# A change to a kernel

A Trainium2 kernel in Tile for eight cores. Each change is traced through the code before it is run; then its result is given, and at the end why.

## The inputs

From the reference program:

~~~python
D_MODEL = 2048
BATCH = 1
SEQ = 256
DEPTH = 1
POOL_WINDOWS = (2, 4, 8, 16)
POOL_GROUPS = 4
POOL_GROUP_DIM = D_MODEL // 16
POOL_WIDTH = POOL_GROUPS * POOL_GROUP_DIM
SB_HEAD_DIM = 128
SB_HEADS = D_MODEL // 256
SB_WIDTH = SB_HEADS * SB_HEAD_DIM
SB_BLOCK = 128
GLA_HEADS = 4
GLA_DK = D_MODEL // 16
GLA_DV = D_MODEL // 16
GLA_KEY_WIDTH = GLA_HEADS * GLA_DK
GLA_WIDTH = GLA_HEADS * GLA_DV
GLA_RANK = 16
GLA_TAU = 16.0
GLA_CHUNK = 64
N_BRANCH = 3
D_FF = ((8 * D_MODEL // 3 + 255) // 256) * 256
RMS_EPS = 1e-6
IN_WIDTHS = (POOL_WIDTH, SB_WIDTH, SB_WIDTH, SB_WIDTH,
             GLA_KEY_WIDTH, GLA_KEY_WIDTH, GLA_WIDTH, GLA_WIDTH, GLA_RANK,
             N_BRANCH * D_MODEL)
IN_COLS = POOL_WIDTH + 3 * SB_WIDTH + 2 * GLA_KEY_WIDTH + 2 * GLA_WIDTH + GLA_RANK + N_BRANCH * D_MODEL
kernel_name = "hybrid_pool_stickbreak_gla_gated"
_first_inputs = setup_float32
_narrow_inputs = setup_float32
~~~

The reference program's inputs, by name, type and shape, before any split over the cores:

~~~text
x: bfloat16 [1, 256, 2048]
c: bfloat16 [1, 2048]
w_ada: bfloat16 [1, 2048, 12288]
b_ada: bfloat16 [1, 12288]
g_norm1: bfloat16 [1, 2048]
w_in: bfloat16 [1, 2048, 11792]
w_pool: bfloat16 [1, 4, 128, 128]
pool_scale: bfloat16 [1, 4, 128]
sb_q_gain: bfloat16 [1, 128]
sb_k_gain: bfloat16 [1, 128]
gla_w_a2: bfloat16 [1, 16, 512]
gla_b_a2: bfloat16 [1, 512]
gla_out_gain: bfloat16 [1, 128]
w_br_pool: bfloat16 [1, 512, 2048]
w_br_sb: bfloat16 [1, 1024, 2048]
w_br_gla: bfloat16 [1, 512, 2048]
w_out: bfloat16 [1, 2048, 2048]
g_norm2: bfloat16 [1, 2048]
w_ff_gate: bfloat16 [1, 2048, 5632]
w_ff_up: bfloat16 [1, 2048, 5632]
w_ff_down: bfloat16 [1, 5632, 2048]
~~~

## The kernel

This version passes the check below. Parts that the changes do not touch are left out, as marked.

~~~python
import numpy as np
import ml_dtypes
from concourse import mybir, bass
BF = mybir.dt.bfloat16
F32 = mybir.dt.float32
U8 = mybir.dt.uint8
AF = mybir.ActivationFunctionType
OP = mybir.AluOpType
P = 128
D = 2048
KT = 16
FF = 704
EPS = 1e-6
LEVELS = (64, 32, 16, 8, 4, 2, 1)
RSP = float(P ** -0.5)
def input_shard_spec():
    return {}
def _consts():
    j = np.arange(P)[:, None]
    i = np.arange(P)[None, :]
    lower = (j > i).astype(np.uint8)
    upper = (j <= i).astype(np.uint8)
# ... lines 23 to 28 left out
    cst = np.concatenate([lower] + sums + [upper] + masks + [j == i], 1).astype(np.uint8)
# ... lines 30 to 41 left out
def kernel(tc, ins, outs):
# ... lines 43 to 48 left out
    par_d = nc.inline_tensor(par_np, name="par_tab")
    eye_d = nc.inline_tensor(np.eye(P, dtype=np.uint8), name="eye_tab")
    pid = nc.sync.partition_id()
    par = pid % 2
    pg = pid // 2
    vpid = nc.vector.partition_id()
    w_in = ins["w_in"][0]
    w_ada = ins["w_ada"][0]
    x = ins["x"][0]
    last = []
    def after(a, b):
        tc.add_manual_dep(a.ins, b.ins.name,
                          mybir.DependencyInfo(mybir.DependencyClass.Sync, mybir.DependencyReason.DATA), reason="order")
    def wload(dst, src, depth=3, gate=None):
        i_ = nc.sync.dma_start(out=dst, in_=src)
        if gate is not None:
            after(i_, gate)
        elif len(last) >= depth:
            after(i_, last[-depth])
        last.append(i_)
        return i_
    def kload(dst, src, parts=2, gate=None):
        v = src.rearrange("(k p) c -> p k c", p=P)
        n = dst.shape[1] // parts
        for h in range(parts):
            wload(dst[:, h * n:(h + 1) * n, :], v[:, h * n:(h + 1) * n, :], gate=gate if h == 0 else None)
    with tc.sbuf_pool(name="w", bufs=1) as wp, tc.sbuf_pool(name="s", bufs=1) as sp, \
            tc.psum_pool(name="ps", bufs=8) as pp:
        def ps(name, shape=None, dt=F32):
            return pp.tile(shape or [P, 512], dt, name=name, tag="p", bufs=8)
        def w8(name, n=256):
            return wp.tile([P, KT, n], BF, name=name, tag="w8", bufs=8)
        stg = sp.tile([P, P], BF, name="stg")
        nc.vector.memset(stg[:], 0.0)
        eye8 = sp.tile([P, P], U8, name="eye8")
        spid = nc.scalar.partition_id()
        nc.scalar.dma_start(out=eye8[:], in_=eye_d[:, :])
        nc.scalar.dma_start(out=stg[0:16, :], in_=ins["c"][0].rearrange("(k i) -> k i", i=P))
        bada = ins["b_ada"][0].rearrange("(j r c i) -> j r c i", j=6, r=8, c=2)
        nc.scalar.dma_start(out=stg[16:28, :], in_=bada[:, bass.ds(spid, 1)].rearrange("j r c i -> j (r c) i"))
        nc.scalar.dma_start(out=stg[28:30, :], in_=ins["g_norm1"][0, bass.ds(spid * 256, 256)].rearrange("(c i) -> c i", i=P))
        nc.scalar.dma_start(out=stg[30:32, :], in_=ins["g_norm2"][0, bass.ds(spid * 256, 256)].rearrange("(c i) -> c i", i=P))
        gpid = nc.gpsimd.partition_id()
        nc.gpsimd.dma_start(out=stg[32:33, :], in_=ins["sb_q_gain"][:, :])
        nc.gpsimd.dma_start(out=stg[33:34, :], in_=ins["sb_k_gain"][:, :])
        nc.gpsimd.dma_start(out=stg[34:35, :], in_=ins["pool_scale"][0, bass.ds(gpid // 2, 1), :])
        nc.gpsimd.dma_start(out=stg[35:36, :], in_=ins["gla_out_gain"][:, :])
        wa_own = sp.tile([P, 2, 16], BF, name="wa_own")
        nc.scalar.dma_start(out=wa_own[:], in_=w_in[bass.ds(spid * 256, 256), 5632:5648].rearrange("(c p) a -> p c a", p=P))
        xt = []
        for t in range(2):
            xt_ = sp.tile([P, D], BF, name=f"x{t}", tag=f"e{t}")
            wload(xt_[:], x[t * P:(t + 1) * P, :])
            xt.append(xt_)
        wada = {}
        def load_ada(j):
            wada[j] = w8(f"wada{j}")
            kload(wada[j][:], w_ada[:, bass.ds(pid * 256 + j * D, 256)])
        load_ada(1)
        load_ada(0)
        mod = sp.tile([P, 12], F32, name="mod")
        m1f = sp.tile([P, 20], F32, name="m1")
        m1 = m1f[:].bitcast(BF)
        m1rf = sp.tile([P, 8, 20], F32, name="m1r")
        m1r = m1rf[:].bitcast(BF)
        vs = sp.tile([P, 256], BF, name="vs")
        vr = sp.tile([P, 8, 256], BF, name="vr")
        ys = [sp.tile([P, 256], BF, name=f"ys{i}") for i in range(2)]
        yr = [sp.tile([P, 8, 256], BF, name=f"yr{i}") for i in range(2)]
        ms = [sp.tile([P, 2, P], BF, name=f"ms{t}") for t in range(2)]
        mr = [sp.tile([P, 8, 2, P], BF, name=f"mr{t}") for t in range(2)]
        XW = (130, 129)
        xsf = [sp.tile([P, XW[t]], F32, name=f"xs{t}") for t in range(2)]
        xs = [b[:].bitcast(BF) for b in xsf]
        xrf = [sp.tile([P, 8, XW[t]], F32, name=f"xr{t}") for t in range(2)]
        xr = [b[:].bitcast(BF) for b in xrf]
        os_ = [sp.tile([P, 256], BF, name=f"os{t}") for t in range(2)]
# ... lines 126 to 128 left out
        def load_blk(name, off, width=P):
            if width == 256:
                wblk[name] = w8(name)
                kload(wblk[name][:], w_in[:, bass.ds(off, width)])
            else:
                wblk[name] = wp.tile([P, KT, width], BF, name=f"w_{name}", tag="w4", bufs=6)
                kload(wblk[name][:], w_in[:, bass.ds(off, width)])
        wA = wp.tile([P, KT, 144], BF, name="wA")
        kload(wA[:, :, 0:P], w_in[:, bass.ds(pg * 128 + par * 1024 + 3584, P)])
        cst8 = sp.tile([P, 17 * P], U8, name="cst8")
        sb8 = sp.tile([P, 384], U8, name="sb8")
        pmat = sp.tile([P, 384], BF, name="pmat")
        parc = sp.tile([P, 2], F32, name="parc")
        wa2 = sp.tile([16, P], BF, name="wa2")
        ba2 = sp.tile([1, P], BF, name="ba2")
        wpool = sp.tile([P, P], BF, name="wpool")
        wload(cst8[:], cst_d[:, :])
        nc.sync.dma_start(out=wa2[:], in_=ins["gla_w_a2"][0][:, bass.ds(pg * 128, 128)])
        nc.sync.dma_start(out=ba2[:], in_=ins["gla_b_a2"][:, bass.ds(pg * 128, 128)])
        load_blk("B", pg * 128 + (1 - par) * 4096)
        nc.sync.dma_start(out=sb8[:], in_=sb_d[:, :])
        nc.sync.dma_start(out=wpool[:], in_=ins["w_pool"][0][bass.ds(pg, 1)].rearrange("g c d -> (g c) d"))
        load_blk("Q", pid * 128 + 512)
        nc.sync.dma_start(out=pmat[:], in_=pool_d[bass.ds(pg, 1)].rearrange("g s t -> (g s) t"))
        nc.sync.dma_start(out=parc[:], in_=par_d[bass.ds(pid, 1)].rearrange("g s t -> (g s) t"))
        load_blk("K", pid * 128 + 1536)
        load_blk("V", pid * 128 + 2560)
        load_blk("R", pg * 128 + 5120)
        xo = sp.tile([P, 2, 256], BF, name="xo")
# ... lines 158 to 169 left out
        wl = wp.tile([P, KT, 384], BF, name="wl")
# ... lines 171 to 180 left out
        for i in range(6):
            t_ = wp.tile([P, D], BF, name=f"wd{i}", tag="w4", bufs=6)
# ... lines 183 to 185 left out
        ident = sp.tile([P, P], F32, name="ident")
        identb = sp.tile([P, P], BF, name="identb")
        nc.vector.tensor_copy(out=identb[:], in_=eye8[:])
        nc.vector.tensor_copy(out=ident[:], in_=eye8[:])
        ones = sp.tile([P, P], BF, name="ones")
        nc.vector.memset(ones[:], 1.0)
        mhalf = sp.tile([P, 2], F32, name="mhalf")
        nc.vector.memset(mhalf[:], -0.5)
        pst = ps("pst", [P, P], BF)
        nc.tensor.transpose(pst[:], stg[:], identb[:])
        col = sp.tile([P, 40], F32, name="col")
        nc.vector.tensor_copy(out=col[:], in_=pst[:, 0:40])
        th = sp.tile([P, KT], F32, name="th")
        hc = sp.tile([P, KT], F32, name="hc")
        cT = sp.tile([P, KT], BF, name="cT")
        nc.scalar.activation(th[:], col[:, 0:16], AF.Tanh, scale=0.5)
        nc.vector.tensor_scalar(out=hc[:], in0=col[:, 0:16], scalar1=0.5, scalar2=None, op0=OP.mult)
        nc.vector.scalar_tensor_tensor(out=cT[:], in0=th[:], scalar=1.0, in1=hc[:], op0=OP.add, op1=OP.mult)
        BAD, G1, G2, QG, KG, PSC, OG = 16, 28, 30, 32, 33, 34, 35
        def rsqrt_mean(buf):
            nc.gpsimd.tensor_tensor(out=buf, in0=buf, in1=mhalf[:, 0:buf.shape[-1]], op=OP.pow)
        def ada(j):
            for c in range(2):
                pm = ps("pm")
                for k in range(KT):
                    nc.tensor.matmul(pm[:, 0:1], wada[j][:, k, c * P:(c + 1) * P], cT[:, k:k + 1],
                                     start=(k == 0), stop=(k == KT - 1))
                i = 2 * j + c
                nc.vector.tensor_tensor(out=mod[:, i:i + 1], in0=pm[:, 0:1], in1=col[:, BAD + i:BAD + i + 1], op=OP.add)
        shared = [m1rf[:], vr[:]] + [b[:] for b in yr + mr + xrf]
        with tc.collective(replica_groups=[list(range(8))], shared_outs=shared, sems=14) as cc:
            sems = list(cc.sems)
            def bcast(dst, src, repeat=None, rearrange=None):
                s = sems.pop()
                inc = cc.remote_dma_broadcast_einops(dst, src, remote_sem=s, repeat=repeat, rearrange=rearrange)
                cc.wait_inc(s, inc, acquire=[dst])
            ss = sp.tile([P, 2, 2], F32, name="ss")
            xns = [sp.tile([P, D], BF, name=f"xn{t}", tag=f"e{2 + t}") for t in range(2)]
            rs1 = sp.tile([P, 2], F32, name="rs1")
            xnT = sp.tile([P, KT, 256], BF, name="xnT")
# ... lines 226 to 233 left out
            for t in range(2):
                nc.vector.tensor_scalar(out=xns[t][:], in0=xt[t][:], scalar1=rs1[:, t:t + 1], scalar2=None, op0=OP.mult)
                for q in range(2):
                    pt = ps("ptx", [P, 8, P], BF)
# ... lines 238 to 246 left out
            nc.vector.scalar_tensor_tensor(out=m1f[:, 0:2], in0=mod[:, 2:4], scalar=1.0, in1=col[:, G1:G1 + 2], op0=OP.add, op1=OP.mult)
            nc.vector.tensor_copy(out=m1[:, 8:40], in_=wa_own[:].rearrange("p c a -> p (c a)"))
            ada(0)
            nc.vector.tensor_copy(out=m1f[:, 2:4], in_=mod[:, 0:2])
            bcast(m1rf[:], m1f[:], repeat="R p f -> S p R f")
            cst = sp.tile([P, 17 * P], BF, name="cst")
            nc.gpsimd.tensor_copy(out=cst[:, 0:9 * P], in_=cst8[:, 0:9 * P])
            nc.vector.tensor_copy(out=wA[:, :, P:144].rearrange("p (r c) a -> p r c a", c=2), in_=m1r[:, :, 8:40].rearrange("p r (c a) -> p r c a", c=2))
            hT = sp.tile([P, KT, 256], BF, name="hT")
            who = "DADDADDADDADDADP"
            for k in range(KT):
# ... lines 258 to 261 left out
                else:
                    e_ = nc.vector if who[k] == "D" else nc.gpsimd
                    e_.tensor_scalar(out=hT[:, k, :], in0=xnT[:, k, :], scalar1=sc, scalar2=sh, op0=OP.mult, op1=OP.add)
            nc.gpsimd.tensor_copy(out=cst[:, 9 * P:], in_=cst8[:, 9 * P:])
            sbm = sp.tile([P, 384], BF, name="sbm")
            nc.gpsimd.tensor_copy(out=sbm[:], in_=sb8[:])
            sbn = sp.tile([P, 384], F32, name="sbn")
            nc.gpsimd.tensor_scalar(out=sbn[:], in0=sbm[:], scalar1=-1.0, scalar2=30000.0, op0=OP.add, op1=OP.mult)
            def projT(name, c=0):
                p_ = ps("T" + name)
                for k in range(KT):
                    nc.tensor.matmul(p_[:, 0:256], wblk[name][:, k, c * P:(c + 1) * P], hT[:, k, :], start=(k == 0), stop=(k == KT - 1))
                return p_
            def projN(name):
                p_ = ps("N" + name)
                for t in range(2):
                    for k in range(KT):
                        nc.tensor.matmul(p_[:, t * P:(t + 1) * P], hT[:, k, t * P:(t + 1) * P], wblk[name][:, k, :], start=(k == 0), stop=(k == KT - 1))
                return p_
# ... lines 281 to 284 left out
            lo = sp.tile([P, 2, 16], BF, name="lo")
            for t in range(2):
                nc.vector.tensor_copy(out=lo[:, t, :], in_=pA[t][:, P:144])
            for t in range(2):
                nc.scalar.copy(out=vs[:, t * P:(t + 1) * P], in_=pA[t][:, 0:P])
            bcast(vr[:], vs[:], repeat="R p f -> S p R f")
            plo = ps("plo", [P, 256], BF)
            lowT = sp.tile([16, 256], BF, name="lowT")
# ... lines 293 to 298 left out
            qg = sp.tile([P, 256], BF, name="qg")
# ... lines 300 to 305 left out
            gn = sp.tile([P, 256], BF, name="gn")
            nc.scalar.activation(gn[:], pX[:, 0:256], AF.Softplus, scale=-1.0)
            pB = projT("B")
            kg = sp.tile([P, 256], BF, name="kg")
            nc.scalar.copy(out=kg[:], in_=pB[:, 0:256])
            E = sp.tile([P, 2, 8, P], BF, name="E", tag="e0")
            for t in range(2):
# ... lines 313 to 316 left out
            qe = sp.tile([P, 2, 8, P], BF, name="qe", tag="e1")
            ke = sp.tile([P, 2, 8, P], BF, name="ke", tag="e2")
            def bc(ap, n):
                return ap.unsqueeze(1).to_broadcast([P, n, P])
            q0, q1 = qg[:, 0:P], qg[:, P:256]
            k0, k1 = kg[:, 0:P], kg[:, P:256]
            nc.vector.tensor_tensor(out=ke[:, 0], in0=bc(k0, 8), in1=E[:, 0], op=OP.mult)
            nc.vector.tensor_tensor(out=qe[:, 0, 1:8], in0=bc(q0, 7), in1=E[:, 0, 1:8], op=OP.mult)
            nc.vector.tensor_tensor(out=qe[:, 1], in0=bc(q1, 8), in1=E[:, 1], op=OP.mult)
            nc.vector.tensor_tensor(out=ke[:, 1, 0:7], in0=bc(k1, 7), in1=E[:, 1, 0:7], op=OP.mult)
            ssq = sp.tile([P, 4], F32, name="ssq")
            sqj = sp.tile([P, P], BF, name="sqj")
            qkf = []
            def qk(name, b):
                p_ = projN(name)
                f_ = sp.tile([P, 256], F32, name=f"f{name}", tag="k1", bufs=2)
                qkf.append(f_)
                for t in range(2):
                    nc.scalar.activation(sqj[:], p_[:, t * P:(t + 1) * P], AF.Square, accum_out=ssq[:, 2 * b + t:2 * b + t + 1])
                nc.vector.tensor_copy(out=f_[:], in_=p_[:, 0:256])
                r_ = ssq[:, 2 * b:2 * b + 2]
                nc.gpsimd.tensor_scalar(out=r_, in0=r_, scalar1=1.0 / P, scalar2=EPS, op0=OP.mult, op1=OP.add)
                rsqrt_mean(r_)
            sm = sp.tile([P, 2, 8, P], BF, name="sm", tag="e0")
            def scores(t):
                o = 1 if t == 0 else 0
                for h in range(2):
                    pS = ps("pS")
                    for i in range(4):
                        l = 4 * h + i
                        dst = pS[:, i * P:(i + 1) * P]
                        if l < 7:
                            nc.tensor.matmul(dst, ke[:, t, o + l, :], qe[:, t, o + l, :], start=True, stop=True)
                        else:
                            nc.tensor.matmul(dst, kg[:, t * P:(t + 1) * P], qg[:, t * P:(t + 1) * P], start=True, stop=True)
                    nc.vector.tensor_tensor(out=sm[:, t, 4 * h:4 * h + 4, :].rearrange("p l i -> p (l i)"), in0=pS[:],
                                            in1=cst[:, (9 + 4 * h) * P:(13 + 4 * h) * P], op=OP.mult)
            qk("Q", 0)
            scores(0)
            qk("K", 1)
            scores(1)
            pS = ps("pSx")
            nc.tensor.matmul(pS[:, 0:P], ke[:, 0, 0, :], qe[:, 1, 7, :], start=True, stop=True)
            sx = sp.tile([P, P], BF, name="sx")
            nc.vector.tensor_copy(out=sx[:], in_=pS[:, 0:P])
            dg = sp.tile([P, 2, P], F32, name="dg", tag="k3")
            for t in range(2):
                nc.vector.tensor_scalar(out=dg[:, t, :], in0=ident[:], scalar1=ssq[:, t:t + 1], scalar2=None, op0=OP.mult)
            qgs = sp.tile([P, 1], F32, name="qgs")
            nc.vector.tensor_scalar(out=qgs[:], in0=col[:, QG:QG + 1], scalar1=RSP, scalar2=None, op0=OP.mult)
            qn = sp.tile([P, 256], F32, name="qn", tag="k2", bufs=2)
            kn = sp.tile([P, 256], F32, name="kn", tag="k2", bufs=2)
            pqT = ps("pqT")
            for t in range(2):
                nc.tensor.matmul(pqT[:, t * P:(t + 1) * P], qkf[0][:, t * P:(t + 1) * P], dg[:, t, :], start=True, stop=True)
            nc.vector.tensor_scalar(out=qn[:], in0=pqT[:, 0:256], scalar1=qgs[:], scalar2=None, op0=OP.mult)
            pkT = ps("pkT")
            for t in range(2):
                nc.tensor.transpose(pkT[:, t * P:(t + 1) * P], qkf[1][:, t * P:(t + 1) * P], ident[:])
            nc.vector.tensor_scalar(out=kn[:], in0=pkT[:, 0:256], scalar1=col[:, KG:KG + 1], scalar2=None, op0=OP.mult)
            pV = projN("V")
            vn = sp.tile([P, 256], BF, name="vn")
            nc.vector.tensor_copy(out=vn[:], in_=pV[:, 0:256])
            pZ = ps("pZ")
            nc.tensor.matmul(pZ[:, 0:256], kn[:, 0:P], qn[:], start=True, stop=True)
            nc.tensor.matmul(pZ[:, 256:384], kn[:, P:256], qn[:, P:256], start=True, stop=True)
            spz = sp.tile([P, 384], F32, name="spz", tag="m15", bufs=2)
            lb = sp.tile([P, 384], F32, name="lb", tag="m15", bufs=2)
            lkm = sp.tile([P, 384], BF, name="lkm")
            for b, (a0, a1) in enumerate(((0, 256), (256, 384))):
                nc.scalar.activation(spz[:, a0:a1], pZ[:, a0:a1], AF.Softplus, scale=ssq[:, 2 + b:3 + b])
            nc.vector.tensor_tensor(out=lkm[:], in0=spz[:], in1=sbm[:], op=OP.mult)
            for b, (a0, a1) in enumerate(((0, 256), (256, 384))):
                nc.vector.scalar_tensor_tensor(out=lb[:, a0:a1], in0=pZ[:, a0:a1], scalar=ssq[:, 2 + b:3 + b], in1=spz[:, a0:a1],
                                               op0=OP.mult, op1=OP.subtract)
            nc.vector.tensor_tensor(out=lb[:], in0=lb[:], in1=sbn[:], op=OP.add)
            ptu = ps("ptu", [P, 256], BF)
            for t in range(2):
                nc.tensor.transpose(ptu[:, t * P:(t + 1) * P], kg[:, t * P:(t + 1) * P], identb[:])
            un = sp.tile([P, 256], BF, name="un")
            nc.scalar.copy(out=un[:], in_=ptu[:])
            pA2 = ps("pA2")
            nc.tensor.matmul(pA2[:, 0:384], cst[:, 0:P], lkm[:], start=True, stop=False)
            nc.tensor.matmul(pA2[:, P:256], ones[:], lkm[:, 256:384], start=False, stop=True)
            nc.vector.tensor_tensor(out=lb[:], in0=lb[:], in1=pA2[:, 0:384], op=OP.subtract)
            aw = sp.tile([P, 384], BF, name="aw")
            nc.scalar.activation(aw[:], lb[:], AF.Exp)
            vg = sp.tile([P, 1, 256], BF, name="vg")
            nc.vector.tensor_copy(out=vg[:], in_=vr[:, bass.ds(vpid // 2 * 2 + 1, 1), :])
# ... lines 406 to 413 left out
            sso = sp.tile([P, 2], F32, name="sso")
            for t in range(2):
                nc.scalar.activation(sqj[:], pO[:, t * P:(t + 1) * P], AF.Square, scale=RSP, accum_out=sso[:, t:t + 1])
            nc.gpsimd.tensor_scalar(out=sso[:], in0=sso[:], scalar1=1.0 / P, scalar2=EPS, op0=OP.mult, op1=OP.add)
            rsqrt_mean(sso[:])
            pR = projN("R")
            thr = sp.tile([P, 256], F32, name="thr", tag="k2", bufs=2)
            nc.scalar.activation(thr[:], pR[:, 0:256], AF.Tanh, scale=0.5)
            sr = sp.tile([P, 256], F32, name="sr", tag="k2", bufs=2)
            nc.vector.scalar_tensor_tensor(out=sr[:], in0=thr[:], scalar=1.0, in1=pR[:, 0:256], op0=OP.add, op1=OP.mult)
            yn = sp.tile([P, 256], BF, name="yn")
# ... lines 425 to 427 left out
            pY = ps("pY")
            nc.tensor.matmul(pY[:, 0:P], vn[:, 0:P], aw[:, 0:P], start=True, stop=True)
            nc.tensor.matmul(pY[:, P:256], vn[:, 0:P], aw[:, P:256], start=True, stop=False)
            nc.tensor.matmul(pY[:, P:256], vn[:, P:256], aw[:, 256:384], start=False, stop=True)
            nc.scalar.copy(out=ys[0][:], in_=pY[:, 0:256])
            bcast(yr[0][:], ys[0][:], repeat="R p f -> S p R f")
            pP = ps("pP")
            nc.tensor.matmul(pP[:, 0:256], un[:, 0:P], pmat[:, 0:256], start=True, stop=False)
            nc.tensor.matmul(pP[:, P:256], un[:, P:256], pmat[:, 256:384], start=False, stop=True)
            plT = sp.tile([P, 256], BF, name="plT")
            nc.scalar.copy(out=plT[:], in_=pP[:, 0:256])
            pP2 = ps("pP2")
            nc.tensor.matmul(pP2[:, 0:256], wpool[:], plT[:], start=True, stop=True)
            sc2 = sp.tile([P, 2], F32, name="sc2")
            nc.vector.tensor_tensor(out=sc2[:, 0:1], in0=col[:, PSC:PSC + 1], in1=parc[:, 0:1], op=OP.mult)
            nc.vector.tensor_tensor(out=sc2[:, 1:2], in0=col[:, OG:OG + 1], in1=parc[:, 1:2], op=OP.mult)
            yp = sp.tile([P, 256], F32, name="yp", tag="k3")
            nc.vector.tensor_scalar(out=yp[:], in0=pP2[:, 0:256], scalar1=sc2[:, 0:1], scalar2=None, op0=OP.mult)
# ... lines 446 to 450 left out
            gt_ = sp.tile([P, D], BF, name="gt", tag="e2")
# ... lines 452 to 460 left out
            xx = sp.tile([P, 4, 256], F32, name="xx", tag="e0")
            xoT, x1T = xx[:, 0:2], xx[:, 2:4]
            nc.vector.tensor_copy(out=xoT, in_=pto[:])
            def br(t):
                tok = slice(t * P, (t + 1) * P)
                for c in range(2):
# ... lines 467 to 473 left out
                    mg = sp.tile([P, 3, P], F32, name="mg", tag="m15", bufs=2)
# ... lines 475 to 479 left out
            late = sp.tile([P, 2048], F32, name="late", tag="xnT")
            x1n = late[:, 768:1280].rearrange("p (t c) -> p t c", t=2)
            ga2b = late[:, 1280:1536]
            v2 = sp.tile([P, 2], F32, name="v2")
            gah = sp.tile([P, 2], F32, name="gah")
            fs = [sp.tile([P, 2, 8, P], BF, name=f"fs{t}", tag=f"e{1 + 2 * t}") for t in range(2)]
            def wo(t):
# ... lines 487 to 497 left out
                sx2 = sp.tile([P, 2, P], BF, name="sx2", bufs=2)
# ... lines 499 to 513 left out
            def col_bcast(dst, src):
                cb = sp.tile([P, P], F32, name="cb", bufs=2)
                nc.vector.tensor_copy(out=cb[:], in_=src.to_broadcast([P, P]))
                pc = ps("pc")
                nc.tensor.matmul(pc[:, 0:P], cb[:], ident[:], start=True, stop=True)
                nc.vector.tensor_copy(out=dst, in_=pc[:, 0:P])
            shc = sp.tile([P, 2, 6], F32, name="shc")
            act = [late[:, t * 384:(t + 1) * 384].bitcast(BF).rearrange("p (m t) -> p m t", m=6) for t in range(2)]
            rsb = [late[:, 1536 + t * P:1664 + t * P] for t in range(2)]
            AW = (P + 1, P)
            def rs2(t):
                s8 = sp.tile([P, 1], F32, name="s8", bufs=2)
                nc.vector.reduce_sum(out=s8[:], in_=xrf[t][:, :, AW[t]:AW[t] + 1].rearrange("p r o -> p (r o)"), axis=mybir.AxisListType.X)
                nc.gpsimd.tensor_scalar(out=s8[:], in0=s8[:], scalar1=1.0 / D, scalar2=EPS, op0=OP.mult, op1=OP.add)
                rsqrt_mean(s8[:])
                col_bcast(rsb[t], s8[:])
            def ffmm(t, lhs):
                p_ = ps("pf")
                for k in range(KT):
                    r, c = divmod(k, 2)
                    nc.tensor.matmul(p_[:, 0:AW[t]], lhs(k), xr[t][:, r, c * AW[t]:(c + 1) * AW[t]], start=(k == 0), stop=(k == KT - 1))
                return p_
            SLt = sp.tile([P, 2048], F32, name="SLt", tag="hT")
            SL = [SLt[:, t * 768:(t + 1) * 768].rearrange("p (m t) -> p m t", m=6) for t in range(2)]
            def gate(t, j):
                if j < 4:
                    p_ = ffmm(t, lambda k: wg[j // 2][:, k, (j % 2) * P:(j % 2) * P + P])
                else:
                    p_ = ffmm(t, lambda k: wl[:, k, (j - 4) * P:(j - 4) * P + P])
                n = 64 if j == 5 else P
                if t == 0:
                    nc.vector.tensor_copy(out=shc[:, 0, j:j + 1], in_=p_[:, P:P + 1])
                tg = sp.tile([P, P], F32, name="tg", bufs=3)
                nc.vector.tensor_tensor(out=tg[0:n], in0=p_[0:n, 0:P], in1=rsb[t][0:n, :], op=OP.mult)
                nc.scalar.activation(SL[t][64:P, j, :], tg[0:64], AF.Silu, bias=shc[0:64, 0, j:j + 1])
                if n == P:
                    nc.scalar.activation(SL[t][0:64, j + 1, :], tg[64:P], AF.Silu, bias=shc[64:P, 0, j:j + 1])
                return p_
            def up(t, m, p_=None):
                a0 = 64 if m == 0 else 0
                if m == 1:
                    p_ = ffmm(t, lambda k: wl[:, k, 256:384])
                elif m > 1:
                    p_ = ffmm(t, lambda k: wu[(m - 2) // 2][:, k, (m % 2) * P:(m % 2) * P + P])
                if t == 0 and m:
                    nc.vector.tensor_copy(out=shc[:, 1, m:m + 1], in_=p_[:, P:P + 1])
                sh = shc[a0:P, 1, m:m + 1] if m else shc[a0:P, 0, 5:6]
                tu = sp.tile([P, P], F32, name="tu", bufs=3)
                nc.vector.tensor_tensor(out=tu[a0:P], in0=p_[a0:P, 0:P], in1=rsb[t][a0:P, :], op=OP.mult)
                def fuse():
                    nc.vector.scalar_tensor_tensor(out=act[t][0:P - a0, m, :], in0=tu[a0:P], scalar=sh, in1=SL[t][a0:P, m, :], op0=OP.add, op1=OP.mult)
                return fuse
            def gu(t, hook=None):
                gate(t, 4)
                f0 = up(t, 0, gate(t, 5))
                f1 = up(t, 1)
                gate(t, 0)
                f0()
                gate(t, 1)
                f1()
                if hook:
                    hook()
                f2 = up(t, 2)
                gate(t, 2)
                f2()
                f3 = up(t, 3)
                gate(t, 3)
                f3()
                up(t, 4)()
                up(t, 5)()
            def down(t, c):
                for q in range(2):
                    pd = ps("pd")
                    for i in range(4):
                        s = 4 * q + i
                        for m in range(6):
                            kk = P if m else 64
                            nc.tensor.matmul(pd[:, i * P:(i + 1) * P], wd[m][0:kk, s * 256 + c * P:s * 256 + c * P + P], act[t][0:kk, m, :],
                                             start=(m == 0), stop=(m == 5))
                    dst = fs[t][:, c, 4 * q:4 * q + 4, :].rearrange("p s t -> p (s t)")
                    if q:
                        nc.scalar.copy(out=dst, in_=pd[:])
                    else:
                        nc.vector.tensor_copy(out=dst, in_=pd[:])
                bcast(fr[t][:, c], fs[t][:, c], rearrange="R p S c -> S p R c")
            def fin(t):
                tok = slice(t * P, (t + 1) * P)
                pf = ps("pfin")
                for c in range(2):
                    for r in range(8):
                        nc.tensor.matmul(pf[:, c * P:(c + 1) * P], fr[t][:, c, r, :], identb[:], start=(r == 0), stop=(r == 7))
                tmp = sp.tile([P, 256], F32, name="tmp", tag="k1", bufs=2)
                nc.vector.tensor_tensor(out=tmp[:], in0=pf[:, 0:256], in1=ga2b, op=OP.mult)
                nc.vector.tensor_tensor(out=os_[t][:], in0=tmp[:], in1=x1n[:, t, :], op=OP.add)
                bcast(or_[t], os_[t][:], repeat="R p f -> S p R f")
                nc.sync.dma_start(out=out[tok, :], in_=or_[t].rearrange("p r c -> p (r c)"))
            def resid():
                for t in range(2):
                    pt = ps("px1")
                    for c in range(2):
                        nc.tensor.transpose(pt[:, c * P:(c + 1) * P], x1T[:, c, t * P:(t + 1) * P], ident[:])
                    nc.vector.tensor_copy(out=x1n[:, t, :], in_=pt[:, 0:256])
            rs2(0)
            gu(0, lambda: rs2(1))
            gu(1, resid)
            ada(5)
            for c in range(2):
                col_bcast(ga2b[:, c * P:(c + 1) * P], mod[:, 10 + c:11 + c])
            down(0, 0)
            down(0, 1)
# ... lines 624 to 627 left out
~~~

## The check

Each version is built for the chip and then run in the instruction-level simulator with its race detector on. The run must end, and the outputs must be finite and agree with the reference within bounds. A version can fail by a data race, a semaphore race, a deadlock, NaN or inf, wrong values, a read of memory that it has not written, or a refusal by the build. The simulator fills memory that was never written with NaN and refuses most reads of bytes that still belong to an earlier tile. Tile gives a tile its slot at its first write; tiles of one tag take their slots in the order in which the code first writes them, while other ready work may be reordered; a deadlock over slots is found when the kernel is built.

## Change 1, to the kernel above

~~~diff
--- before.py
+++ after.py
@@ -84,22 +84,28 @@
         spid = nc.scalar.partition_id()
         nc.scalar.dma_start(out=eye8[:], in_=eye_d[:, :])
         nc.scalar.dma_start(out=stg[0:16, :], in_=ins["c"][0].rearrange("(k i) -> k i", i=P))
-        bada = ins["b_ada"][0].rearrange("(j r c i) -> j r c i", j=6, r=8, c=2)
-        nc.scalar.dma_start(out=stg[16:28, :], in_=bada[:, bass.ds(spid, 1)].rearrange("j r c i -> j (r c) i"))
-        nc.scalar.dma_start(out=stg[28:30, :], in_=ins["g_norm1"][0, bass.ds(spid * 256, 256)].rearrange("(c i) -> c i", i=P))
-        nc.scalar.dma_start(out=stg[30:32, :], in_=ins["g_norm2"][0, bass.ds(spid * 256, 256)].rearrange("(c i) -> c i", i=P))
+        wa_own = sp.tile([P, 2, 16], BF, name="wa_own")
+        nc.scalar.dma_start(out=wa_own[:], in_=w_in[bass.ds(spid * 256, 256), 5632:5648].rearrange("(c p) a -> p c a", p=P))
+        dmy = sp.tile([P, 1], F32, name="dmy")
+        dmo = sp.tile([P, 1], F32, name="dmo")
+        nc.vector.memset(dmy[:], 0.0)
+        def preload(f):
+            nc.scalar.activation(dmo[:], dmy[:], f)
+        preload(AF.Tanh)
         gpid = nc.gpsimd.partition_id()
         nc.gpsimd.dma_start(out=stg[32:33, :], in_=ins["sb_q_gain"][:, :])
         nc.gpsimd.dma_start(out=stg[33:34, :], in_=ins["sb_k_gain"][:, :])
         nc.gpsimd.dma_start(out=stg[34:35, :], in_=ins["pool_scale"][0, bass.ds(gpid // 2, 1), :])
         nc.gpsimd.dma_start(out=stg[35:36, :], in_=ins["gla_out_gain"][:, :])
-        wa_own = sp.tile([P, 2, 16], BF, name="wa_own")
-        nc.scalar.dma_start(out=wa_own[:], in_=w_in[bass.ds(spid * 256, 256), 5632:5648].rearrange("(c p) a -> p c a", p=P))
         xt = []
         for t in range(2):
             xt_ = sp.tile([P, D], BF, name=f"x{t}", tag=f"e{t}")
             wload(xt_[:], x[t * P:(t + 1) * P, :])
             xt.append(xt_)
+        bada = ins["b_ada"][0].rearrange("(j r c i) -> j r c i", j=6, r=8, c=2)
+        nc.sync.dma_start(out=stg[16:28, :], in_=bada[:, bass.ds(pid, 1)].rearrange("j r c i -> j (r c) i"))
+        nc.sync.dma_start(out=stg[28:30, :], in_=ins["g_norm1"][0, bass.ds(pid * 256, 256)].rearrange("(c i) -> c i", i=P))
+        nc.sync.dma_start(out=stg[30:32, :], in_=ins["g_norm2"][0, bass.ds(pid * 256, 256)].rearrange("(c i) -> c i", i=P))
         wada = {}
         def load_ada(j):
             wada[j] = w8(f"wada{j}")
@@ -145,12 +151,13 @@
         wload(cst8[:], cst_d[:, :])
         nc.sync.dma_start(out=wa2[:], in_=ins["gla_w_a2"][0][:, bass.ds(pg * 128, 128)])
         nc.sync.dma_start(out=ba2[:], in_=ins["gla_b_a2"][:, bass.ds(pg * 128, 128)])
+        nc.sync.dma_start(out=parc[:], in_=par_d[bass.ds(pid, 1)].rearrange("g s t -> (g s) t"))
+        gB = len(last)
         load_blk("B", pg * 128 + (1 - par) * 4096)
+        load_blk("Q", pid * 128 + 512)
         nc.sync.dma_start(out=sb8[:], in_=sb_d[:, :])
         nc.sync.dma_start(out=wpool[:], in_=ins["w_pool"][0][bass.ds(pg, 1)].rearrange("g c d -> (g c) d"))
-        load_blk("Q", pid * 128 + 512)
         nc.sync.dma_start(out=pmat[:], in_=pool_d[bass.ds(pg, 1)].rearrange("g s t -> (g s) t"))
-        nc.sync.dma_start(out=parc[:], in_=par_d[bass.ds(pid, 1)].rearrange("g s t -> (g s) t"))
         load_blk("K", pid * 128 + 1536)
         load_blk("V", pid * 128 + 2560)
         load_blk("R", pg * 128 + 5120)
@@ -191,17 +198,20 @@
         nc.vector.memset(ones[:], 1.0)
         mhalf = sp.tile([P, 2], F32, name="mhalf")
         nc.vector.memset(mhalf[:], -0.5)
-        pst = ps("pst", [P, P], BF)
-        nc.tensor.transpose(pst[:], stg[:], identb[:])
         col = sp.tile([P, 40], F32, name="col")
-        nc.vector.tensor_copy(out=col[:], in_=pst[:, 0:40])
         th = sp.tile([P, KT], F32, name="th")
         hc = sp.tile([P, KT], F32, name="hc")
         cT = sp.tile([P, KT], BF, name="cT")
-        nc.scalar.activation(th[:], col[:, 0:16], AF.Tanh, scale=0.5)
-        nc.vector.tensor_scalar(out=hc[:], in0=col[:, 0:16], scalar1=0.5, scalar2=None, op0=OP.mult)
-        nc.vector.scalar_tensor_tensor(out=cT[:], in0=th[:], scalar=1.0, in1=hc[:], op0=OP.add, op1=OP.mult)
+        qgs = sp.tile([P, 1], F32, name="qgs")
         BAD, G1, G2, QG, KG, PSC, OG = 16, 28, 30, 32, 33, 34, 35
+        def small():
+            pst = ps("pst", [P, P], BF)
+            nc.tensor.transpose(pst[:], stg[:], identb[:])
+            nc.vector.tensor_copy(out=col[:], in_=pst[:, 0:40])
+            nc.scalar.activation(th[:], col[:, 0:16], AF.Tanh, scale=0.5)
+            nc.vector.tensor_scalar(out=hc[:], in0=col[:, 0:16], scalar1=0.5, scalar2=None, op0=OP.mult)
+            nc.vector.scalar_tensor_tensor(out=cT[:], in0=th[:], scalar=1.0, in1=hc[:], op0=OP.add, op1=OP.mult)
+            nc.vector.tensor_scalar(out=qgs[:], in0=col[:, QG:QG + 1], scalar1=RSP, scalar2=None, op0=OP.mult)
         def rsqrt_mean(buf):
             nc.gpsimd.tensor_tensor(out=buf, in0=buf, in1=mhalf[:, 0:buf.shape[-1]], op=OP.pow)
         def ada(j):
@@ -233,6 +243,8 @@
                 rsqrt_mean(r_)
             for t in range(2):
                 nc.vector.tensor_scalar(out=xns[t][:], in0=xt[t][:], scalar1=rs1[:, t:t + 1], scalar2=None, op0=OP.mult)
+            small()
+            for t in range(2):
                 for q in range(2):
                     pt = ps("ptx", [P, 8, P], BF)
                     for i in range(8):
@@ -247,10 +259,9 @@
             nc.vector.scalar_tensor_tensor(out=m1f[:, 0:2], in0=mod[:, 2:4], scalar=1.0, in1=col[:, G1:G1 + 2], op0=OP.add, op1=OP.mult)
             nc.vector.tensor_copy(out=m1[:, 8:40], in_=wa_own[:].rearrange("p c a -> p (c a)"))
             ada(0)
-            nc.vector.tensor_copy(out=m1f[:, 2:4], in_=mod[:, 0:2])
+            m1w = nc.vector.tensor_copy(out=m1f[:, 2:4], in_=mod[:, 0:2])
+            after(last[gB], m1w)
             bcast(m1rf[:], m1f[:], repeat="R p f -> S p R f")
-            cst = sp.tile([P, 17 * P], BF, name="cst")
-            nc.gpsimd.tensor_copy(out=cst[:, 0:9 * P], in_=cst8[:, 0:9 * P])
             nc.vector.tensor_copy(out=wA[:, :, P:144].rearrange("p (r c) a -> p r c a", c=2), in_=m1r[:, :, 8:40].rearrange("p r (c a) -> p r c a", c=2))
             hT = sp.tile([P, KT, 256], BF, name="hT")
             who = "DADDADDADDADDADP"
@@ -262,11 +273,9 @@
                 else:
                     e_ = nc.vector if who[k] == "D" else nc.gpsimd
                     e_.tensor_scalar(out=hT[:, k, :], in0=xnT[:, k, :], scalar1=sc, scalar2=sh, op0=OP.mult, op1=OP.add)
-            nc.gpsimd.tensor_copy(out=cst[:, 9 * P:], in_=cst8[:, 9 * P:])
-            sbm = sp.tile([P, 384], BF, name="sbm")
-            nc.gpsimd.tensor_copy(out=sbm[:], in_=sb8[:])
-            sbn = sp.tile([P, 384], F32, name="sbn")
-            nc.gpsimd.tensor_scalar(out=sbn[:], in0=sbm[:], scalar1=-1.0, scalar2=30000.0, op0=OP.add, op1=OP.mult)
+            cst = sp.tile([P, 17 * P], BF, name="cst")
+            nc.gpsimd.tensor_copy(out=cst[:, 0:9 * P], in_=cst8[:, 0:9 * P])
+            preload(AF.Softplus)
             def projT(name, c=0):
                 p_ = ps("T" + name)
                 for k in range(KT):
@@ -288,6 +297,11 @@
             for t in range(2):
                 nc.scalar.copy(out=vs[:, t * P:(t + 1) * P], in_=pA[t][:, 0:P])
             bcast(vr[:], vs[:], repeat="R p f -> S p R f")
+            nc.gpsimd.tensor_copy(out=cst[:, 9 * P:], in_=cst8[:, 9 * P:])
+            sbm = sp.tile([P, 384], BF, name="sbm")
+            nc.gpsimd.tensor_copy(out=sbm[:], in_=sb8[:])
+            sbn = sp.tile([P, 384], F32, name="sbn")
+            nc.gpsimd.tensor_scalar(out=sbn[:], in0=sbm[:], scalar1=-1.0, scalar2=30000.0, op0=OP.add, op1=OP.mult)
             plo = ps("plo", [P, 256], BF)
             lowT = sp.tile([16, 256], BF, name="lowT")
             for t in range(2):
@@ -305,6 +319,7 @@
                 nc.tensor.matmul(o, ones[0:1, :], ba2[:], start=False, stop=True)
             gn = sp.tile([P, 256], BF, name="gn")
             nc.scalar.activation(gn[:], pX[:, 0:256], AF.Softplus, scale=-1.0)
+            preload(AF.Exp)
             pB = projT("B")
             kg = sp.tile([P, 256], BF, name="kg")
             nc.scalar.copy(out=kg[:], in_=pB[:, 0:256])
@@ -320,20 +335,13 @@
                 return ap.unsqueeze(1).to_broadcast([P, n, P])
             q0, q1 = qg[:, 0:P], qg[:, P:256]
             k0, k1 = kg[:, 0:P], kg[:, P:256]
-            nc.vector.tensor_tensor(out=ke[:, 0], in0=bc(k0, 8), in1=E[:, 0], op=OP.mult)
-            nc.vector.tensor_tensor(out=qe[:, 0, 1:8], in0=bc(q0, 7), in1=E[:, 0, 1:8], op=OP.mult)
-            nc.vector.tensor_tensor(out=qe[:, 1], in0=bc(q1, 8), in1=E[:, 1], op=OP.mult)
-            nc.vector.tensor_tensor(out=ke[:, 1, 0:7], in0=bc(k1, 7), in1=E[:, 1, 0:7], op=OP.mult)
             ssq = sp.tile([P, 4], F32, name="ssq")
             sqj = sp.tile([P, P], BF, name="sqj")
-            qkf = []
-            def qk(name, b):
-                p_ = projN(name)
-                f_ = sp.tile([P, 256], F32, name=f"f{name}", tag="k1", bufs=2)
-                qkf.append(f_)
+            sqk = [sp.tile([P, 256], F32, name=f"f{b}", tag="k1", bufs=2) for b in range(2)]
+            def qk_norm(p_, b):
                 for t in range(2):
                     nc.scalar.activation(sqj[:], p_[:, t * P:(t + 1) * P], AF.Square, accum_out=ssq[:, 2 * b + t:2 * b + t + 1])
-                nc.vector.tensor_copy(out=f_[:], in_=p_[:, 0:256])
+                nc.vector.tensor_copy(out=sqk[b][:], in_=p_[:, 0:256])
                 r_ = ssq[:, 2 * b:2 * b + 2]
                 nc.gpsimd.tensor_scalar(out=r_, in0=r_, scalar1=1.0 / P, scalar2=EPS, op0=OP.mult, op1=OP.add)
                 rsqrt_mean(r_)
@@ -351,58 +359,51 @@
                             nc.tensor.matmul(dst, kg[:, t * P:(t + 1) * P], qg[:, t * P:(t + 1) * P], start=True, stop=True)
                     nc.vector.tensor_tensor(out=sm[:, t, 4 * h:4 * h + 4, :].rearrange("p l i -> p (l i)"), in0=pS[:],
                                             in1=cst[:, (9 + 4 * h) * P:(13 + 4 * h) * P], op=OP.mult)
-            qk("Q", 0)
+            nc.vector.tensor_tensor(out=ke[:, 0], in0=bc(k0, 8), in1=E[:, 0], op=OP.mult)
+            nc.vector.tensor_tensor(out=qe[:, 0, 1:8], in0=bc(q0, 7), in1=E[:, 0, 1:8], op=OP.mult)
+            pQ = projN("Q")
+            qk_norm(pQ, 0)
+            preload(AF.Softplus)
+            nc.vector.tensor_tensor(out=qe[:, 1], in0=bc(q1, 8), in1=E[:, 1], op=OP.mult)
+            nc.vector.tensor_tensor(out=ke[:, 1, 0:7], in0=bc(k1, 7), in1=E[:, 1, 0:7], op=OP.mult)
+            dg = sp.tile([P, 2, P], F32, name="dg", tag="k3")
+            for t in range(2):
+                nc.vector.tensor_scalar(out=dg[:, t, :], in0=ident[:], scalar1=ssq[:, t:t + 1], scalar2=None, op0=OP.mult)
             scores(0)
-            qk("K", 1)
+            pqT = ps("pqT")
+            for t in range(2):
+                nc.tensor.matmul(pqT[:, t * P:(t + 1) * P], sqk[0][:, t * P:(t + 1) * P], dg[:, t, :], start=True, stop=True)
+            qn = sp.tile([P, 256], F32, name="qn", tag="k2", bufs=2)
+            kn = sp.tile([P, 256], F32, name="kn", tag="k2", bufs=2)
+            nc.vector.tensor_scalar(out=qn[:], in0=pqT[:, 0:256], scalar1=qgs[:], scalar2=None, op0=OP.mult)
+            pK = projN("K")
+            qk_norm(pK, 1)
             scores(1)
+            pkT = ps("pkT")
+            for t in range(2):
+                nc.tensor.transpose(pkT[:, t * P:(t + 1) * P], sqk[1][:, t * P:(t + 1) * P], ident[:])
+            nc.vector.tensor_scalar(out=kn[:], in0=pkT[:, 0:256], scalar1=col[:, KG:KG + 1], scalar2=None, op0=OP.mult)
             pS = ps("pSx")
             nc.tensor.matmul(pS[:, 0:P], ke[:, 0, 0, :], qe[:, 1, 7, :], start=True, stop=True)
+            ptu = ps("ptu", [P, 256], BF)
+            for t in range(2):
+                nc.tensor.transpose(ptu[:, t * P:(t + 1) * P], kg[:, t * P:(t + 1) * P], identb[:])
             sx = sp.tile([P, P], BF, name="sx")
             nc.vector.tensor_copy(out=sx[:], in_=pS[:, 0:P])
-            dg = sp.tile([P, 2, P], F32, name="dg", tag="k3")
-            for t in range(2):
-                nc.vector.tensor_scalar(out=dg[:, t, :], in0=ident[:], scalar1=ssq[:, t:t + 1], scalar2=None, op0=OP.mult)
-            qgs = sp.tile([P, 1], F32, name="qgs")
-            nc.vector.tensor_scalar(out=qgs[:], in0=col[:, QG:QG + 1], scalar1=RSP, scalar2=None, op0=OP.mult)
-            qn = sp.tile([P, 256], F32, name="qn", tag="k2", bufs=2)
-            kn = sp.tile([P, 256], F32, name="kn", tag="k2", bufs=2)
-            pqT = ps("pqT")
-            for t in range(2):
-                nc.tensor.matmul(pqT[:, t * P:(t + 1) * P], qkf[0][:, t * P:(t + 1) * P], dg[:, t, :], start=True, stop=True)
-            nc.vector.tensor_scalar(out=qn[:], in0=pqT[:, 0:256], scalar1=qgs[:], scalar2=None, op0=OP.mult)
-            pkT = ps("pkT")
-            for t in range(2):
-                nc.tensor.transpose(pkT[:, t * P:(t + 1) * P], qkf[1][:, t * P:(t + 1) * P], ident[:])
-            nc.vector.tensor_scalar(out=kn[:], in0=pkT[:, 0:256], scalar1=col[:, KG:KG + 1], scalar2=None, op0=OP.mult)
-            pV = projN("V")
-            vn = sp.tile([P, 256], BF, name="vn")
-            nc.vector.tensor_copy(out=vn[:], in_=pV[:, 0:256])
+            vg = sp.tile([P, 1, 256], BF, name="vg")
+            nc.vector.tensor_copy(out=vg[:], in_=vr[:, bass.ds(vpid // 2 * 2 + 1, 1), :])
             pZ = ps("pZ")
             nc.tensor.matmul(pZ[:, 0:256], kn[:, 0:P], qn[:], start=True, stop=True)
             nc.tensor.matmul(pZ[:, 256:384], kn[:, P:256], qn[:, P:256], start=True, stop=True)
             spz = sp.tile([P, 384], F32, name="spz", tag="m15", bufs=2)
             lb = sp.tile([P, 384], F32, name="lb", tag="m15", bufs=2)
             lkm = sp.tile([P, 384], BF, name="lkm")
-            for b, (a0, a1) in enumerate(((0, 256), (256, 384))):
+            blocks = ((0, 0, 256), (1, 256, 384))
+            for b, a0, a1 in blocks:
                 nc.scalar.activation(spz[:, a0:a1], pZ[:, a0:a1], AF.Softplus, scale=ssq[:, 2 + b:3 + b])
-            nc.vector.tensor_tensor(out=lkm[:], in0=spz[:], in1=sbm[:], op=OP.mult)
-            for b, (a0, a1) in enumerate(((0, 256), (256, 384))):
-                nc.vector.scalar_tensor_tensor(out=lb[:, a0:a1], in0=pZ[:, a0:a1], scalar=ssq[:, 2 + b:3 + b], in1=spz[:, a0:a1],
-                                               op0=OP.mult, op1=OP.subtract)
-            nc.vector.tensor_tensor(out=lb[:], in0=lb[:], in1=sbn[:], op=OP.add)
-            ptu = ps("ptu", [P, 256], BF)
-            for t in range(2):
-                nc.tensor.transpose(ptu[:, t * P:(t + 1) * P], kg[:, t * P:(t + 1) * P], identb[:])
+            preload(AF.Exp)
             un = sp.tile([P, 256], BF, name="un")
             nc.scalar.copy(out=un[:], in_=ptu[:])
-            pA2 = ps("pA2")
-            nc.tensor.matmul(pA2[:, 0:384], cst[:, 0:P], lkm[:], start=True, stop=False)
-            nc.tensor.matmul(pA2[:, P:256], ones[:], lkm[:, 256:384], start=False, stop=True)
-            nc.vector.tensor_tensor(out=lb[:], in0=lb[:], in1=pA2[:, 0:384], op=OP.subtract)
-            aw = sp.tile([P, 384], BF, name="aw")
-            nc.scalar.activation(aw[:], lb[:], AF.Exp)
-            vg = sp.tile([P, 1, 256], BF, name="vg")
-            nc.vector.tensor_copy(out=vg[:], in_=vr[:, bass.ds(vpid // 2 * 2 + 1, 1), :])
             pO = ps("pO")
             for t in range(2):
                 dst = pO[:, t * P:(t + 1) * P]
@@ -416,6 +417,38 @@
                 nc.scalar.activation(sqj[:], pO[:, t * P:(t + 1) * P], AF.Square, scale=RSP, accum_out=sso[:, t:t + 1])
             nc.gpsimd.tensor_scalar(out=sso[:], in0=sso[:], scalar1=1.0 / P, scalar2=EPS, op0=OP.mult, op1=OP.add)
             rsqrt_mean(sso[:])
+            pV = projN("V")
+            nc.vector.tensor_tensor(out=lkm[:], in0=spz[:], in1=sbm[:], op=OP.mult)
+            for b, a0, a1 in blocks:
+                nc.vector.scalar_tensor_tensor(out=lb[:, a0:a1], in0=pZ[:, a0:a1], scalar=ssq[:, 2 + b:3 + b], in1=spz[:, a0:a1],
+                                               op0=OP.mult, op1=OP.subtract)
+            nc.vector.tensor_tensor(out=lb[:], in0=lb[:], in1=sbn[:], op=OP.add)
+            pA2 = ps("pA2")
+            nc.tensor.matmul(pA2[:, 0:384], cst[:, 0:P], lkm[:], start=True, stop=False)
+            nc.tensor.matmul(pA2[:, P:256], ones[:], lkm[:, 256:384], start=False, stop=True)
+            nc.vector.tensor_tensor(out=lb[:], in0=lb[:], in1=pA2[:, 0:384], op=OP.subtract)
+            aw = sp.tile([P, 384], BF, name="aw")
+            nc.scalar.activation(aw[:], lb[:], AF.Exp)
+            vn = sp.tile([P, 256], BF, name="vn")
+            nc.vector.tensor_copy(out=vn[:], in_=pV[:, 0:256])
+            pP = ps("pP")
+            nc.tensor.matmul(pP[:, 0:256], un[:, 0:P], pmat[:, 0:256], start=True, stop=False)
+            nc.tensor.matmul(pP[:, P:256], un[:, P:256], pmat[:, 256:384], start=False, stop=True)
+            plT = sp.tile([P, 256], BF, name="plT")
+            nc.scalar.copy(out=plT[:], in_=pP[:, 0:256])
+            pP2 = ps("pP2")
+            sc2 = sp.tile([P, 2], F32, name="sc2")
+            nc.vector.tensor_tensor(out=sc2[:, 0:1], in0=col[:, PSC:PSC + 1], in1=parc[:, 0:1], op=OP.mult)
+            nc.vector.tensor_tensor(out=sc2[:, 1:2], in0=col[:, OG:OG + 1], in1=parc[:, 1:2], op=OP.mult)
+            pY = ps("pY")
+            nc.tensor.matmul(pY[:, 0:P], vn[:, 0:P], aw[:, 0:P], start=True, stop=True)
+            nc.tensor.matmul(pY[:, P:256], vn[:, 0:P], aw[:, P:256], start=True, stop=False)
+            nc.tensor.matmul(pY[:, P:256], vn[:, P:256], aw[:, 256:384], start=False, stop=True)
+            nc.vector.tensor_copy(out=ys[0][:], in_=pY[:, 0:256])
+            bcast(yr[0][:], ys[0][:], repeat="R p f -> S p R f")
+            nc.tensor.matmul(pP2[:, 0:256], wpool[:], plT[:], start=True, stop=True)
+            yp = sp.tile([P, 256], F32, name="yp", tag="k3")
+            nc.vector.tensor_scalar(out=yp[:], in0=pP2[:, 0:256], scalar1=sc2[:, 0:1], scalar2=None, op0=OP.mult)
             pR = projN("R")
             thr = sp.tile([P, 256], F32, name="thr", tag="k2", bufs=2)
             nc.scalar.activation(thr[:], pR[:, 0:256], AF.Tanh, scale=0.5)
@@ -425,24 +458,6 @@
             for t in range(2):
                 ts_ = slice(t * P, (t + 1) * P)
                 nc.vector.scalar_tensor_tensor(out=yn[:, ts_], in0=pO[:, ts_], scalar=sso[:, t:t + 1], in1=sr[:, ts_], op0=OP.mult, op1=OP.mult)
-            pY = ps("pY")
-            nc.tensor.matmul(pY[:, 0:P], vn[:, 0:P], aw[:, 0:P], start=True, stop=True)
-            nc.tensor.matmul(pY[:, P:256], vn[:, 0:P], aw[:, P:256], start=True, stop=False)
-            nc.tensor.matmul(pY[:, P:256], vn[:, P:256], aw[:, 256:384], start=False, stop=True)
-            nc.scalar.copy(out=ys[0][:], in_=pY[:, 0:256])
-            bcast(yr[0][:], ys[0][:], repeat="R p f -> S p R f")
-            pP = ps("pP")
-            nc.tensor.matmul(pP[:, 0:256], un[:, 0:P], pmat[:, 0:256], start=True, stop=False)
-            nc.tensor.matmul(pP[:, P:256], un[:, P:256], pmat[:, 256:384], start=False, stop=True)
-            plT = sp.tile([P, 256], BF, name="plT")
-            nc.scalar.copy(out=plT[:], in_=pP[:, 0:256])
-            pP2 = ps("pP2")
-            nc.tensor.matmul(pP2[:, 0:256], wpool[:], plT[:], start=True, stop=True)
-            sc2 = sp.tile([P, 2], F32, name="sc2")
-            nc.vector.tensor_tensor(out=sc2[:, 0:1], in0=col[:, PSC:PSC + 1], in1=parc[:, 0:1], op=OP.mult)
-            nc.vector.tensor_tensor(out=sc2[:, 1:2], in0=col[:, OG:OG + 1], in1=parc[:, 1:2], op=OP.mult)
-            yp = sp.tile([P, 256], F32, name="yp", tag="k3")
-            nc.vector.tensor_scalar(out=yp[:], in0=pP2[:, 0:256], scalar1=sc2[:, 0:1], scalar2=None, op0=OP.mult)
             pyT = ps("pyT", [P, 256], BF)
             for t in range(2):
                 nc.tensor.transpose(pyT[:, t * P:(t + 1) * P], yn[:, t * P:(t + 1) * P], identb[:])
@@ -563,24 +578,6 @@
                 def fuse():
                     nc.vector.scalar_tensor_tensor(out=act[t][0:P - a0, m, :], in0=tu[a0:P], scalar=sh, in1=SL[t][a0:P, m, :], op0=OP.add, op1=OP.mult)
                 return fuse
-            def gu(t, hook=None):
-                gate(t, 4)
-                f0 = up(t, 0, gate(t, 5))
-                f1 = up(t, 1)
-                gate(t, 0)
-                f0()
-                gate(t, 1)
-                f1()
-                if hook:
-                    hook()
-                f2 = up(t, 2)
-                gate(t, 2)
-                f2()
-                f3 = up(t, 3)
-                gate(t, 3)
-                f3()
-                up(t, 4)()
-                up(t, 5)()
             def down(t, c):
                 for q in range(2):
                     pd = ps("pd")
@@ -614,9 +611,28 @@
                         nc.tensor.transpose(pt[:, c * P:(c + 1) * P], x1T[:, c, t * P:(t + 1) * P], ident[:])
                     nc.vector.tensor_copy(out=x1n[:, t, :], in_=pt[:, 0:256])
             rs2(0)
-            gu(0, lambda: rs2(1))
-            gu(1, resid)
+            gate(0, 4)
+            f0 = [up(0, 0, gate(0, 5))]
+            rs2(1)
+            gate(1, 4)
+            f0.append(up(1, 0, gate(1, 5)))
+            f1 = [up(t, 1) for t in range(2)]
+            for t in range(2):
+                gate(t, 0)
+                f0[t]()
+            for t in range(2):
+                gate(t, 1)
+                f1[t]()
+            resid()
+            for m in (2, 3):
+                f2 = [up(t, m) for t in range(2)]
+                for t in range(2):
+                    gate(t, m)
+                    f2[t]()
             ada(5)
+            for m in (4, 5):
+                for t in range(2):
+                    up(t, m)()
             for c in range(2):
                 col_bcast(ga2b[:, c * P:(c + 1) * P], mod[:, 10 + c:11 + c])
             down(0, 0)
@@ -625,3 +641,13 @@
             fin(0)
             down(1, 1)
             fin(1)
+        kinds = {"InstMatmult", "InstActivation", "InstTensorTensor", "InstTensorScalarPtr", "InstTensorCopy", "InstTensorReduce",
+                 "InstRemoteDMABroadcastHostgenTriggerAnt"}
+        prev = {}
+        for i_ in list(nc.cur_bb.bb.instructions):
+            if type(i_).__name__ not in kinds:
+                continue
+            e_ = i_.engine
+            if e_ in prev:
+                tc.add_manual_dep(i_, prev[e_], mybir.DependencyInfo(mybir.DependencyClass.NoSync, mybir.DependencyReason.DATA), reason="order")
+            prev[e_] = i_.name
~~~

### Trace

1. Hunks in order.
- The `bada`, `g_norm1` and `g_norm2` DMAs into `stg[16:32]` go from the scalar queue to sync. `wa_own` moves up, and `dmy`, `dmo` and `preload` are new.
- `parc` and "Q" load earlier. `gB = len(last)` marks the first "B" load.
- The `pst`/`col`/`cT` work becomes `small()`, with `qgs` added, and is called after the `xns` writes.
- `after(last[gB], m1w)` is new. `cst`, `sbm` and `sbn` move down.
- The Q/K/scores/V section is reordered: tags k1, k2, k3, m15, e0 and PSUM tag p.
- pP, pY and yp move before pR. `ys[0]` is written by vector.
- `gu` is removed. The gate/up sequence now interleaves both t: tags tg (3), tu (3), s8 (2), cb (2), p (8).
- A closing loop over `nc.cur_bb.bb.instructions` adds NoSync dependencies per engine.

2. Are the `stg` rows complete before `small()` reads them? `nc.vector.memset(stg[:], 0.0)` precedes every row DMA. The sync DMAs write rows 16:28, 28:30 and 30:32, the same ranges as before, with `pid` taken from sync. The reader `nc.tensor.transpose(pst[:], stg[:], identb[:])` comes later in the code, so Tile tracks the read after write. `dmy` is memset before `preload` reads it, and `dmo` is only written. `col`, `cT` and `qgs` are written in `small()` before the `ada` calls that read `cT`. Closed.

3. Can the gate on `m1w` form a cycle? The first DMA of "B" waits on the vector write `m1f[:, 2:4]`. That write needs `mod[:, 0:2]`, from `ada(0)`, which needs `wada[0]` and `cT`. `load_ada(1)`, `load_ada(0)`, the x loads and the `stg` rows all stand before "B" on sync. The index `gB` is taken just before `load_blk("B", ...)`, so `last[gB]` is B's first half. No load that `m1w` needs lies behind it. No cycle here.

4. Direction of the closing loop. `after(a, b)` calls `tc.add_manual_dep(a.ins, b.ins.name, ...)`, used as `after(i_, last[-depth])`, so the first argument follows the second. The loop calls `tc.add_manual_dep(i_, prev[e_], ...)`. Each matmul, activation, tensor_tensor and so on therefore follows the previous listed instruction of its engine. Data dependencies alone agree with code order. Slots need a separate test: a tile's first write must not stand on its engine ahead of work that frees its slot.

5. SBUF tags in the attention section, under pinned order.
- e0: E is last read by `qe[:, 1]` and `ke[:, 1, 0:7]`, both before `scores(0)` writes `sm`.
- k1: f0 and f1 fill two slots; `tmp` is far later.
- k2: qn and kn are last read by the pZ matmuls; thr and sr come after.
- k3: dg is last read by the pqT matmuls, before yp.
- m15: spz and lb end before mg.

All five fit.

6. PSUM tag p, eight slots. The longest holder is pO, read by `yn`. After pO come pV, pA2, pP, pY, pP2 and pR, so seven tiles are involved. pZ lives across pO and pV and is read before pA2. ptu lives from before pZ to `un`, which precedes pO. In the feed-forward part each `p_` is consumed by vector in the same call, except gate(t,5), which `up(t, 0, ...)` consumes next. Fits.

7. tg and tu. tg is read by the activations of the same `gate` call, so three slots suffice. tu is different, because its reader sits in the deferred `fuse`. Each `up` allocates `tu = sp.tile([P, P], F32, name="tu", bufs=3)` and immediately writes it with `nc.vector.tensor_tensor(out=tu[a0:P], ...)`. By hand:
- `f0 = [up(0, 0, gate(0, 5))]`: tu #1, slot 0.
- `f0.append(up(1, 0, gate(1, 5)))`: tu #2, slot 1.
- `f1 = [up(t, 1) for t in range(2)]`: tu #3 takes slot 2, and tu #4 needs a fourth slot.

No fuse has been called yet; the first is `f0[0]()`, after `gate(0, 0)`. The removed `gu` held two: `f0` and `f1`, then `f0()`.

8. Can tu #4's write simply be delayed? tu #1 is freed only after `f0[0]()` reads it. That fuse also reads `SL[0][64:P, 0, :]`, written by the Silu of `gate(0, 0)`, which reads `tg` from `nc.vector.tensor_tensor(out=tg[0:n], ...)`. This tensor_tensor is on vector, and "InstTensorTensor" is in `kinds`, as tu #4's write is. The chain makes gate(0,0)'s tensor_tensor follow tu #4's write. So tu #4's write waits for a slot, the slot waits for `f0[0]`, `f0[0]` waits for gate(0,0), and gate(0,0) waits for tu #4's write. The other possible releases give no way out: tu #2 needs `f0[1]`, and tu #3 needs `f1[0]`, both later still. This does not depend on which instruction class `scalar_tensor_tensor` carries.

9. Remaining places, briefly. The later steps `for m in (2, 3)` hold two tu each, and m = 4, 5 one each, so they fit. `resid()` writes `late[:, 768:1280]`, disjoint from `act` (0:768) and `rsb` (1536:1792). `rs2(1)` now runs earlier but reads `xrf[1]`, which is acquired in code before it. The new operands are vector reads of one PSUM tensor at a time, and gpsimd touches SBUF only. Lines 624 to 627 and the bodies of `br` and `wo` are not visible and are not needed for the finding.

10. Weighing. The cycle over tag tu holds on every schedule, since both ends are pinned on vector, and it is found while the kernel is built. Without the closing chain the fourth write could have moved behind `f0[0]`; the chain removes that freedom. If the loop's list did not contain these instructions, the cycle would vanish. The forecast is a deadlock over slots at build.

Verdict before the run: it deadlocks (chance of passing: 6 in 100).

### Result

The version deadlocked.

~~~text
concourse.bass_interp.DeadlockException: Deadlock detected!
Tile tu_1359 (needed by I-1360, InstTensorTensor from kernel.py::577) is waiting for a slot of tag 'tu' (without tag= or offset=, a tile's tag is its name) of pool 's' (bufs=3); all of that tag's slots are held by tu_1268, tu_1320, tu_1340.
Tile pf_1479 (needed by I-1480, InstMatmult from kernel.py::549) is waiting for a slot of tag 'p' of pool 'ps' (bufs=8); all of that tag's slots are held by pf_1342, pf_1361, pf_1384, pf_1406, pf_1429, pf_1459, px1_1451, px1_1455.
If the tiles on a line above must be live at the same time, raise bufs= for their tag or give some of them another tag.
Core 0, ins I-1378, InstTensorCopy from kernel.py::560 deadlocked waiting for instruction I-1360, InstTensorTensor from kernel.py::577 to start in instruction I-1378
Core 0, ins I-1380, InstTensorTensor from kernel.py::562 deadlocked waiting for instruction I-1378, InstTensorCopy from kernel.py::560 to start in instruction I-1380
Core 0, ins I-1381, InstActivation from kernel.py::563 deadlocked waiting for instruction I-1380, InstTensorTensor from kernel.py::562 to complete in instruction I-1381
Core 0, ins I-1381, InstActivation from kernel.py::563 deadlocked waiting for instruction I-1378, InstTensorCopy from kernel.py::560 to complete in instruction I-1381
Core 0, ins I-1382, InstActivation from kernel.py::565 deadlocked waiting for instruction I-1380, InstTensorTensor from kernel.py::562 to complete in instruction I-1382
Core 0, ins I-1382, InstActivation from kernel.py::565 deadlocked waiting for instruction I-1378, InstTensorCopy from kernel.py::560 to complete in instruction I-1382
Core 0, ins I-1382, InstActivation from kernel.py::565 deadlocked waiting for instruction I-1381, InstActivation from kernel.py::563 to start in instruction I-1382
Core 0, ins I-1383, InstTensorScalarPtr from kernel.py::579 deadlocked waiting for instruction I-1381, InstActivation from kernel.py::563 to complete in instruction I-1383
[cut]
~~~

## Trying a fix

Steps 7 and 8 found it: tu_1359 is the fourth `tu`, its write I-1360 waits behind tu_1268, tu_1320 and tu_1340, and I-1378 and I-1380 of `gate(0, 0)` wait behind I-1360. A repair must run `f0[0]` before `up(1, 1)`, which costs no SBUF.

~~~diff
--- before.py
+++ after.py
@@ -617,8 +617,10 @@
             gate(1, 4)
             f0.append(up(1, 0, gate(1, 5)))
-            f1 = [up(t, 1) for t in range(2)]
-            for t in range(2):
-                gate(t, 0)
-                f0[t]()
+            f1 = [up(0, 1)]
+            gate(0, 0)
+            f0[0]()
+            f1.append(up(1, 1))
+            gate(1, 0)
+            f0[1]()
             for t in range(2):
                 gate(t, 1)
~~~

Three `tu` tiles are live when `f0[0]` runs; it frees one, and `up(1, 1)` takes it, so the count never exceeds three. The m = 2 and 3 steps hold two. `shc` is still written by t = 0 first. The `pf_1479` wait should vanish, since its slots' readers sit behind the same cycle. What remains is a fault hidden behind the deadlock, in the long attention reordering or in left-out loads; the message lists no waiting weight tile, which favours a pass. Chance of passing: 78 in 100.

The patched version passed the check.

The pass confirms that running `f0[0]` before `up(1, 1)` removes the cycle within three slots; the patched version was not run on a chip. The patch cures the fault for the check. It gives up part of the interleaving: `up(1, 1)` now follows `gate(0, 0)`. "A repair must run `f0[0]` before `up(1, 1)`" is too strong: by count, a fourth `tu` slot at its `bufs=3` would also do, untested here.

## Why change 1 failed

A tile takes its slot at its first write and gives it back after its last reader, so where the closing loop pins the vector order, the tiles whose writes stand before the first deferred `fuse()` must fit in `bufs`. Here four `tu` writes stood before `f0[0]()`, against three slots. The rule comes from Tile's slot allocation. Before the change `gu` ran one `t` at a time and held at most two `tu` tiles, and no closing loop chained the vector work.

On a chip. The build stops while the instructions are being ordered, so no program exists and nothing reaches a chip.

The trace in hindsight. Steps 7 and 8 decided it: the count of `tu` writes before the first fuse, and the vector chain that keeps `gate(0, 0)` behind the fourth.

Step 3 speaks of the `stg` rows as standing on sync: only rows 16 to 31 do. Rows 0 to 15 come on the scalar queue and rows 32 to 35 on gpsimd, so they are not behind "B" either, and its conclusion is unchanged. Step 9 is wrong that lines 624 to 627 are not visible: the diff's last hunk prints 625 to 627 (`fin(0)`, `down(1, 1)`, `fin(1)`), though the finding does not turn on them.

To carry over. When tiles are read by deferred closures, count the tiles written before the first closure runs against `bufs`. If they exceed it, check whether data dependencies or per-engine order edges stop the releasing work from going before the write that needs the slot.
